# A change to a kernel

A Trainium2 kernel in raw Bass. Each change is traced through the code before it is run; then its result is given, and at the end why.

## The inputs

From the reference program:

~~~python
D_MODEL = 2048
BATCH = 1
SEQ = 256
DEPTH = 1
HEAD_DIM = 128
N_HEADS = D_MODEL // HEAD_DIM
MIX_W = N_HEADS * HEAD_DIM
A_HEADS = 3 * N_HEADS // 8
C_HEADS = N_HEADS // 4
B_HEADS = N_HEADS - A_HEADS - C_HEADS
A_W = A_HEADS * HEAD_DIM
B_W = B_HEADS * HEAD_DIM
C_W = C_HEADS * HEAD_DIM
DIL_PATTERNS = ((128, 1), (512, 4), (2048, 16))
BAND_BLK = 128
NSA_KV = 2
NSA_GROUP = B_HEADS // NSA_KV
KV_W = NSA_KV * HEAD_DIM
CMP_LEN = 32
CMP_STRIDE = 16
SLC_LEN = 64
SLC_TOPN = 8
NSA_WINDOW = 512
FORCE = 1e4
MOBA_BLK = 256
MOBA_TOPK = 3
GATHER_QBLK = 16
REL_BUCKETS = 32
REL_MAX_DIST = 1024
PEER_HEADS = 8
PEER_NKEYS = 128
PEER_EXPERTS = PEER_NKEYS * PEER_NKEYS
PEER_DQ = 256
PEER_TOPK = 16
PEER_TOKBLK = 128
PLE_DIM = 256
EPS = 1e-6
PROJ_SPLITS = (A_W, A_W, A_W, B_W, KV_W, KV_W, KV_W, KV_W, KV_W, KV_W, 3 * B_HEADS, C_W, C_W, C_W)
PROJ_COLS = sum(PROJ_SPLITS)
PROJ_BOUNDS = tuple(int(c) for c in np.cumsum(PROJ_SPLITS)[:-1])
_drawn_inputs = setup_inputs
def setup_inputs(seed: int = 0) -> dict:
    key = jax.random.key(seed)
    k = jax.random.split(key, 20)
    f32 = jnp.float32
    def nrm(kk, shape, scale):
        return jax.random.normal(kk, shape, f32) * scale
    return {
        'x': nrm(k[0], (BATCH, SEQ, D_MODEL), 1.0),
        'p': nrm(k[1], (DEPTH, BATCH, SEQ, PLE_DIM), 1.0),
        'ln_mix': 1.0 + nrm(k[2], (DEPTH, D_MODEL), 0.02),
        'w_in': nrm(k[3], (DEPTH, D_MODEL, PROJ_COLS), D_MODEL ** -0.5),
        'cmp_wk': nrm(k[4], (DEPTH, CMP_LEN, HEAD_DIM, HEAD_DIM), (CMP_LEN * HEAD_DIM) ** -0.5),
        'cmp_wv': nrm(k[5], (DEPTH, CMP_LEN, HEAD_DIM, HEAD_DIM), (CMP_LEN * HEAD_DIM) ** -0.5),
        'cmp_pos': nrm(k[6], (DEPTH, CMP_LEN, HEAD_DIM), 0.1),
        'out_norm': 1.0 + nrm(k[7], (DEPTH, MIX_W), 0.02),
        'w_out': nrm(k[8], (DEPTH, MIX_W, D_MODEL), MIX_W ** -0.5),
        'rel_bias': nrm(k[9], (REL_BUCKETS, N_HEADS), 0.5),
        'ln_ffn': 1.0 + nrm(k[10], (DEPTH, D_MODEL), 0.02),
        'peer_wq': nrm(k[11], (DEPTH, D_MODEL, PEER_HEADS * PEER_DQ), D_MODEL ** -0.5),
        'peer_keys': nrm(k[12], (DEPTH, PEER_HEADS, 2, PEER_NKEYS, PEER_DQ // 2), (PEER_DQ // 2) ** -0.5),
        'peer_u': nrm(k[13], (DEPTH, PEER_EXPERTS, D_MODEL), D_MODEL ** -0.5),
        'peer_v': nrm(k[14], (DEPTH, PEER_EXPERTS, D_MODEL), PEER_HEADS ** -0.5),
        'ln_ple': 1.0 + nrm(k[15], (DEPTH, D_MODEL), 0.02),
        'ple_gate': nrm(k[16], (DEPTH, D_MODEL, D_MODEL), D_MODEL ** -0.5),
        'ple_proj': nrm(k[17], (DEPTH, PLE_DIM, D_MODEL), PLE_DIM ** -0.5),
        'ln_final': 1.0 + nrm(k[18], (D_MODEL,), 0.02),
    }
def setup_inputs(seed=0):
    import zlib
    import numpy as np
    out = dict(_drawn_inputs(seed))
    spreads = {}
    factors = {'out_norm': 2.83, 'ln_ffn': 8.617, 'ln_ple': 64.0, 'ln_final': 8.126}
    for name, (base, spread) in spreads.items():
        noise = np.random.default_rng([zlib.crc32(name.encode()), seed]).standard_normal(out[name].shape)
        drawn = base * np.exp(spread * noise) if base else spread * noise
        out[name] = __import__('jax').numpy.asarray(drawn.astype(out[name].dtype))
    for name, factor in factors.items():
        out[name] = (out[name] * factor).astype(out[name].dtype)
    return out
~~~

## The kernel

This version passes the check below. Parts that the changes do not touch are left out, as marked.

~~~python
import math
import numpy as np
import concourse.bass as bass
from concourse import mybir
SEQ, D, HD = 256, 2048, 128
P = 128
TT = SEQ // P
KT = D // P
A_H, B_H, C_H, KV = 6, 6, 4, 2
NH = A_H + B_H + C_H
GROUP = B_H // KV
GATES = 3 * B_H
# ... lines 13 to 15 left out
PEER_H, NKEYS, TOPK = 8, 128, 16
# ... lines 17 to 31 left out
IN_ORDER = [KC // 2, VC // 2, *range(QB // 2, KC // 2), KS // 2, VS // 2, KW // 2, VW // 2,
            *[(u + 2 * n) // 2 for n in range(A_H // 2) for u in (QA, KA, VA)],
            QC // 2, KCC // 2, QC // 2 + 1, KCC // 2 + 1, VCC // 2, VCC // 2 + 1]
AT_GROUP = {g: n for n, g in enumerate(IN_ORDER)}
PLAIN_GROUPS = 3
def accumulators():
    of_chunk, last_of_group, count = [], [], 0
    for n, g in enumerate(IN_ORDER):
        apart = int(n >= PLAIN_GROUPS and g not in V_GROUPS)
        of_chunk += [count, count + apart]
        count += 1 + apart
        last_of_group.append(count)
    return of_chunk, last_of_group
ACC_OF, EVACS = accumulators()
def by_unit(j):
    return j // 2 >= PLAIN_GROUPS and IN_ORDER[j // 2] not in V_GROUPS
UNIT_ORD = {j: n for n, j in enumerate(j for j in range(2 * len(IN_ORDER)) if by_unit(j))}
Q_UNIT = [*range(QA, QA + A_H), *range(QB, QB + B_H), *range(QC, QC + C_H)]
SQ_UNIT = [*range(KA, KA + A_H), *range(KS, KS + B_H), *range(KCC, KCC + C_H)]
CHUNK_K, CHUNK_C = 8, 256
XP, XK = 4, 4
HALVED = 3
WQ_K, WQ_RING = 8, 4
WQ_PER = KT // WQ_K
WQ_AHEAD = 4
RING = 4
GRING = 8
SIDE, SIDE_FROM = 8, 4
SLOTS = PEER_H * TOPK
# ... lines 61 to 67 stand in the diff
TOKB = 4
RLEN = 384
def bias_table():
    dist = 255 - np.arange(RLEN)
    d = np.maximum(dist, 0)
    exact = BUCKETS // 2
    logd = np.log(np.maximum(d, 1).astype(np.float32) / np.float32(exact))
    large = exact + (logd / np.float32(math.log(MAX_DIST / exact)) * np.float32(BUCKETS - exact)).astype(np.int32)
    bucket = np.where(d < exact, d, np.clip(large, exact, BUCKETS - 1))
    out = np.zeros((BUCKETS + 2, NH + RLEN), np.float32)
    out[BUCKETS, :A_H] = 1.0
    out[BUCKETS + 1, A_H:NH] = 1.0
    out[bucket, NH + np.arange(RLEN)] = 1.0
    count = (dist <= 128).astype(int) + (dist % 4 == 0) + (dist % 16 == 0)
    dilated = np.where((dist >= 0) & (count > 0), np.log(np.maximum(count, 1)), NEG)
    out[BUCKETS, NH:] = dilated
    out[BUCKETS + 1, NH:] = np.where(dist >= 0, 0.0, NEG)
    return out
def calls():
    out = []
    for h in range(B_H):
        g = h // GROUP
        out.append((QB + h, KS + g, VS + g, A_H + h, A_H + h, "full", 3 * h + 1, True, False))
        out.append((QB + h, KW + g, VW + g, A_H + h, A_H + h, "full", 3 * h + 2, False, False))
        out.append((QB + h, g, g, A_H + h, A_H + h, "cmp", 3 * h, False, True))
    for h in range(A_H):
        out.append((QA + h, KA + h, VA + h, h, h, "full", None, True, True))
# ... lines 95 to 109 left out
        self.before, self.per_turn = self.n, per_turn
# ... lines 111 to 114 left out
def build(nc, x, p, ln_mix, w_in, cmp_wk, cmp_wv, cmp_pos, out_norm, w_out, rel_bias, ln_ffn,
# ... lines 116 to 120 left out
    def at(name, offset, shape, dt=fp32):
        return nc.alloc_sbuf_tensor_at(name, shape, dt, offset=base + offset)
# ... lines 123 to 129 left out
    KB = 1024
# ... lines 131 to 152 left out
    wq_ahead = [at(f"wq_ahead{r}", (72, 88, 80, 96)[r] * KB, [P, WQ_K, CHUNK_C]) for r in range(WQ_AHEAD)]
    xf = at("xf", 136 * KB, [P, KT, SEQ])
    fsq = [at(f"fsq{b}", (168 + 2 * b) * KB, [P, TT, CHUNK_C]) for b in range(4)]
    qt = at("qt", 64 * KB, [P, 4, 2, SEQ])
    keyst = at("keyst", 190 * KB, [P, 2 * PEER_H, NKEYS])
    scores = at("scores", 168 * KB, [P, TT * PEER_H, 2, NKEYS])
    keys = at("keys", 176 * KB, [P, 2 * PEER_H, HD])
    pproj = [at(f"pproj{k}", (160, 32)[k] * KB, [P, D]) for k in range(PLE // P)]
    pp_made = at("pp_made", 56 * KB, [P, TT, D])
    ptile = at("ptile", 40 * KB, [P, TT, PLE])
    ptt = at("ptt", 42 * KB, [P, PLE // P, SEQ])
    spread = at("spread", 32 * KB, [P, TT, NKEYS, P])
    rows = [at(f"rows{r}", (96 + 8 * r) * KB, [P, D]) for r in range(GRING)]
    side_row = at("side_row", 160 * KB, [P, D])
    early_rows = [at(f"early_rows{r}", (72, 88, 80)[r] * KB, [P, D]) for r in range(3)] + rows[0:5]
    step0_rows, late_rows = 2 * rows[1:5], rows[5:8] + rows[0:5]
    HOTS = [2, 4]
    o_spread = [190 * KB, 160 * KB]
    tsl = [at("tsl0", 198 * KB, [P, 3, P]), at("tsl1", 201 * KB, [P, 3, P])]
    hots = [[at(f"hots_{t}_{b}", o_spread[t] + 4 * b * KB, [P, 2, TOKB, NKEYS]) for b in range(HOTS[t])] for t in range(TT)]
    hot1 = [[pair[:, 0, :, :] for pair in hots[t]] for t in range(TT)]
    hot2 = [[pair[:, 1, :, :] for pair in hots[t]] for t in range(TT)]
    vraw = [at(f"vraw{r}", 176 * KB + 4 * VDENSE * r, [P, VDENSE]) for r in range(VRING)]
    vlo = [at(f"vlo{r}", 176 * KB + 4 * VDENSE * r, [P, VDENSE], f32r) for r in range(VRING)]
    vhi = [at(f"vhi{b}", 160 * KB + 4 * VDENSE * b, [P, VDENSE], f32r) for b in range(2)]
    vrow = [at(f"vrow{r}", 16 * KB + 4 * VGATH * r, [P, VGATH]) for r in range(5)]
    vrow += [at(f"vrow{r}", 160 * KB + 8 * VDENSE + 4 * VGATH * (r - 5), [P, VGATH]) for r in (5, 6)]
# ... lines 180 to 185 stand in the diff
    sig = [at(f"sig{b}", (152 + 2 * b) * KB, [P, TT * CHUNK_C]) for b in range(2)]
    place, cursor = placer(172 * KB)
    wg = place("wg", [P, KT, GATES])
    wghi = place("wghi", [P, KT, GATES], f32r)
    wglo = place("wglo", [P, KT, GATES], f32r)
    tabl = place("tabl", [BUCKETS + 2, NH + RLEN])
    rvec = at("rvec", 152 * KB, [NH, RLEN])
    assert cursor[0] <= 184 * KB
    place, cursor = placer(188 * KB)
    vct = place("vct", [P, KV, NCMP])
    xcmp = place("xcmp", [P, 2, CMP_LEN, KV, NCMP])
    kct = place("kct", [P, KV, NCMP])
    gates = place("gates", [P, TT, GATES])
    ksb = place("ksb", [KV * NCMP, 2, HD])
    vcm = place("vcm", [P, KV, HD])
    assert cursor[0] <= 200 * KB, cursor[0]
    place, cursor = placer(184 * KB)
    s1 = place("s1", [P, 2, NKEYS])
    s2 = place("s2", [P, 2, NKEYS])
    cand = place("cand", [P, TOPK, TOPK])
    cand2 = place("cand2", [P, TOPK, TOPK])
    pick = place("pick", [P, 2, TOPK, TOPK])
    assert cursor[0] <= 190 * KB
    place, cursor = placer(200 * KB)
    ident = place("ident", [P, P])
    ones = place("ones", [P, P])
    posn = at("posn", 200 * KB + 1024, [CMP_LEN, HD])
# ... lines 213 to 244 left out
    vidx = [place(f"vidx{r}", [P, TT, VBODY // 2], i32) for r in range(2)]
# ... lines 246 to 251 left out
    v_blocks = [slice(sum(VCOLS[:b]), sum(VCOLS[:b + 1])) for b in range(VBLK)]
# ... lines 253 to 284 left out
    TURNS_BEFORE = {s: sum(TURNS[t] for t in stages[:n]) for n, s in enumerate(stages)}
# ... lines 286 to 311 left out
    v_landed = [sem(f"v_landed{r}") for r in range(VRING)]
    chi_ready, clo_ready, vhi_ready, vlo_ready = sem("chi_ready"), sem("clo_ready"), sem("vhi_ready"), sem("vlo_ready")
    v_hi_mm, v_lo_mm = sem("v_hi_products"), sem("v_lo_products")
# ... lines 315 to 326 left out
    CALLS = calls()
# ... lines 328 to 339 left out
    for c, call in enumerate(CALLS):
        if call[7]:
            HEAD_ORD[call[4]] = len(HEAD_ORD)
    LAST = {c: call[4] for c, call in enumerate(CALLS) if call[8]}
# ... lines 344 to 354 left out
    def dots_through(s):
        return (SIDE_FROM * TOPK + (TOPK - 1) * (s - SIDE_FROM)) if not isinstance(s, int) or s >= SIDE_FROM else s * TOPK
# ... lines 357 to 363 left out
    V_TURNS = NKEYS // VBODY
    WIDE_TURNS = 3
    WIDE_BANKS = {"out": [(0, 1), (4, 5)], "gate": [(0, 1), (3, 4)]}
# ... lines 367 to 381 left out
    with block:
        @block.sync
        def _(sp):
# ... lines 385 to 392 left out
            def stream(stage, ngroups, after=None, between=None):
# ... lines 394 to 396 left out
                def turn(i, peeled, narrow=False):
                    for r in range(RING):
# ... lines 399 to 405 left out
                        if narrow:
                            sp.dma_start(raw[r][:, :, :], view[:, r % 2, :, bass.ds(col, CHUNK_C)])\
                                .then_inc(landed[r], 16)
                        else:
                            sp.dma_start(wide(raw[r]), wide_view[:, r, :, bass.ds(2 * i * CHUNK_C, 2 * CHUNK_C)])\
# ... lines 411 to 414 left out
                if stage == "gate":
                    sp.wait_ge(clo_ready, NKEYS)
# ... lines 417 to 476 left out
            def v_load(c, r):
                sp.dma_start(vraw[r % VRING][:, :], vview[:, bass.ds(c, 1), :]
                             .rearrange("q o d -> q (o d)")).then_inc(v_landed[r % VRING], 16)
            for c in range(VBODY):
                if c >= VRING:
                    sp.wait_ge(v_lo_mm, c - VRING + 1)
                v_load(c, c)
            with sp.Fori(1, V_TURNS) as i:
                for r in range(VBODY):
                    sp.wait_ge(v_lo_mm, VBODY * i + r - VRING + 1)
                    v_load(VBODY * i + r, r)
            sp.wait_ge(clo_ready, NKEYS - VRING)
# ... lines 489 to 497 left out
        def _(pool):
# ... lines 499 to 513 left out
            for n, g in enumerate((ln_ffn, ln_ple)):
                pool.dma_start(gainn[n * KT:(n + 1) * KT, :], g[0].rearrange("(k q) -> k q", q=P)).then_inc(small_in, 16)
            def split_first_lo(stage):
                pool.wait_ge(hi_ready[stage], 1)
                pool.tensor_tensor(wlo[0][:, :, :], raw[0][:, :, :], whi[0][:, :, :].bitcast(fp32), ALU.subtract)\
# ... lines 519 to 525 left out
            for kv, unit in ((0, KC), (1, VC)):
                for g in range(KV):
                    a = pr[:, unit + g, :]
                    win = bass.AP(tensor=a.tensor, offset=a.offset, ap=[a.ap[0], [1, CMP_LEN], [CMP_STRIDE, NCMP]])
# ... lines 530 to 535 left out
            tile1 = bass.AP(tensor=rdram.tensor, offset=P - 1, ap=[shift, heads, [1, SEQ]])
            tile0 = bass.AP(tensor=rdram.tensor, offset=SEQ - 1, ap=[shift, heads, [1, P]])
# ... lines 538 to 556 left out
            def unpack(s):
# ... lines 558 to 562 left out
                ps.did(pool.tensor_tensor(pick[:, :, :, :], bidxf[:, :, :, None].broadcast_to([P, 2, TOPK, TOPK]),
                                          iota[:, None, None, 0:TOPK].broadcast_to([P, 2, TOPK, TOPK]), ALU.subtract))
# ... lines 565 to 571 left out
            def name_experts(s, b):
                slots = bass.ds(s * TOPK, TOPK)
# ... lines 574 to 590 left out
            def side_fetch(s, b, row):
                pool.wait_ge(side_dotted, s - SIDE_FROM + 1)
                pool.nop(nofuse=True)
                pool.indirect_dma_start(row[:, :], None, peer_u[0],
                                        bass.IndirectOffsetOnAxis(ap=expert[b][:, SIDE:SIDE + 1], axis=0))\
# ... lines 596 to 602 left out
            def fetch(pairs, peeled, last=False, rings=2 * [late_rows], sides=2 * [None], before=None):
                for b in range(2):
# ... lines 605 to 609 left out
                    for k in range(TOPK):
                        slot = k % GRING
                        if before is not None and k in PIECES_AT:
                            side_product(s - 1, before[0], before[1], PIECES_AT.index(k))
                        if side is None or k != SIDE:
# ... lines 615 to 617 left out
                            elif side is not None:
# ... lines 619 to 624 left out
                            dst = ring[slot]
                            pool.indirect_dma_start(dst[:, :], None, peer_u[0],
                                                    bass.IndirectOffsetOnAxis(ap=expert[b][:, k:k + 1], axis=0))\
                                .then_inc(fetched[slot], 16)
                        if side is not None and k == SIDE_AT:
# ... lines 630 to 656 left out
            def v_index(i, half):
                pool.tensor_copy(vidx[half][:, :, :], by_tile[:, :, bass.ds(VBODY * i + half * VBODY // 2, VBODY // 2)])\
                    .then_inc(vidx_ready, 1)
            def v_fetch(i, half, first=False, last=False):
                idx, count = vidx[half], VBODY // 2
                c0 = VBODY * i + half * count
                pool.wait_ge(vidx_ready, 2 * i + half + 1)
                pool.nop(nofuse=True)
                for j in range(TT * count):
                    if first and j in FIRST_OVER_HOTS:
                        pool.wait_ge(hot2_ready, SPREADS)
                        pool.wait_ge(spread_sb[1], SPREADS)
                    if not first and j % TT == 0:
                        pool.wait_ge(v_used, TT * c0 + j + TT - VROWS)
                        pool.nop(nofuse=True)
                    pool.indirect_dma_start(vrow[j][:, :], None, v_gathered,
                                            bass.IndirectOffsetOnAxis(ap=idx[:, j % TT, j // TT:j // TT + 1], axis=0))\
# ... lines 674 to 677 left out
            def weigh_hots(i, m):
# ... lines 679 to 681 left out
                pool.tensor_tensor(hot2[1][m][:, :, :], hot2[1][m][:, :, :],
                                   tsl[1][:, 2, bass.ds(TOKB * q, TOKB)][:, :, None].broadcast_to([P, TOKB, NKEYS]),
# ... lines 684 to 692 left out
            v_fetch(0, 0, first=True)
            v_fetch(0, 1)
            with pool.Fori(1, V_TURNS - 1) as i:
                v_fetch(i, 0)
                v_fetch(i, 1)
            v_fetch(V_TURNS - 1, 0, last=True)
            v_fetch(V_TURNS - 1, 1, last=True)
            pool.wait_ge(clo_ready, NKEYS)
# ... lines 701 to 708 left out
        def _(act):
# ... lines 710 to 714 left out
            def half_high(c):
# ... lines 716 to 720 left out
                act.copy(whi[n % 2][:, ks, :], raw[n][:, ks, :]).then_inc(hi_ready["in"], 1)
            def split_hi(stage, turn, r, peeled):
# ... lines 723 to 725 left out
                act.copy(whi[r % 2][:, :, :], raw[r][:, :, :]).then_inc(hi_ready[stage], 1)
# ... lines 727 to 752 left out
            act.copy(zsum[0][:, 0:1], ones[:, 0:1]).then_inc(side_dotted, 1)
# ... lines 754 to 765 left out
            def gate_weights_hi():
                act.wait_ge(wg_in, 16)
                act.copy(wghi[:, :, :], wg[:, :, :]).then_inc(gate_split, 1)
# ... lines 769 to 778 left out
            def copy_low_product(j):
# ... lines 780 to 783 left out
                act.copy(pr[:, unit, :], in_bank(j)[:, SEQ:2 * SEQ]).then_inc(low_copied, 1)
# ... lines 785 to 793 left out
            def copy_pt(c):
# ... lines 795 to 798 left out
                act.copy(pts[c % 2][0:rows_, 0:w], bank[4][0:rows_, 0:w]).then_inc(s_pts, 1)
            def head_out(c):
                h = LAST[c]
                act.wait_ge(s_pv, c + 1)
                act.copy(pr[:, Q_UNIT[h], :], bank[6 + HEAD_ORD[h] % 2][:, 0:SEQ]).then_inc(s_ot, 1)
# ... lines 804 to 812 left out
            def y_high(n):
# ... lines 814 to 816 left out
                act.copy(xthi[:, a:b, :], heads(n, Q_UNIT)).then_inc(y_hi, 1)
# ... lines 818 to 868 left out
            def take_keys(n):
                act.wait_ge(kt_mm, n + 1)
                act.copy(keyst[:, 4 * n:4 * n + 4, :], bank[6 + n % 2][:, :].rearrange("p (a k) -> p a k", a=4))\
# ... lines 872 to 886 left out
            def take_queries(g):
# ... lines 888 to 890 left out
                act.copy(qt[:, g % 4, :, :], bank[g % 2][:, :].rearrange("p (u t) -> p u t", u=2)).then_inc(evac["wq"], 1)
# ... lines 892 to 904 left out
            def step_scores(s):
                act.wait_ge(s1_read, 4 * s)
                act.copy(s1[:, :, :], scores[:, bass.ds(s, 1), :, :].rearrange("p o c k -> p (o c) k"))\
                    .then_inc(s1_ready, 1)
            def copy_x(tt):
                act.copy(xps[tt][:, :], xn[:, tt, :]).then_inc(x_copied, 1)
# ... lines 911 to 917 left out
            def gelu(turn, b, side=None):
                s = 2 * turn + b
                if side is not None:
# ... lines 921 to 930 left out
            def first_tile_queries(g):
                act.wait_ge(first_queries, g + 1)
                act.copy(qt[:, g, :, 0:P], bank[g][:, 0:2 * P].rearrange("p (u t) -> p u t", u=2)).then_inc(first_sb, 1)
# ... lines 934 to 937 left out
            def second_tile_queries(g):
                act.wait_ge(mm_done["wq"], WQ_PER * (g + 1))
                act.copy(qt[:, g, :, P:SEQ], bank[3 - g][:, 0:2 * P].rearrange("p (u t) -> p u t", u=2))\
# ... lines 941 to 970 left out
            for k in range(PLE // P):
                act.wait_ge(pt2_mm, k + 1)
                act.copy(ptt[:, k, :], bank[2 + k][:, 0:SEQ]).then_inc(pt2_sb, 1)
            for n in range(8):
                act.wait_ge(pp_mm, n + 1)
                tt, cb = n // 4, n % 4
                act.copy(pp_made[:, tt, cb * 512:(cb + 1) * 512], bank[n % 2][:, :]).then_inc(pp_sb, 1)
# ... lines 978 to 982 left out
            def take_spread(tt, q, m):
                act.wait_ge(spread_mm[tt], q + 1)
                act.copy(spread[:, tt, :, bass.ds(TOKB * q, TOKB)].rearrange("p i t -> p t i"),
                         bank[SPREAD_BANK[m % HOTS[tt]]][:, :].rearrange("p (t i) -> p t i", t=TOKB)).then_inc(spread_sb[tt], 1)
            def tile0_hots(q, m, peeled):
# ... lines 988 to 990 left out
                for c in range(2):
                    for a in range(TOKB):
                        act.activation(h[c][:, a, :], iota[:, :], ACT.Abs, scale=-1.0,
                                       bias=tsl[0][:, c, bass.ds(TOKB * q + a, 1)]).then_inc(hot_dist, 1)
# ... lines 995 to 1000 left out
                for a in range(TOKB):
                    act.activation(h[1][:, a, :], h[1][:, a, :], ACT.Copy,
                                   scale=tsl[0][:, 2, bass.ds(TOKB * q + a, 1)]).then_inc(hot_ready, 1)
            def peer(i, spreading, last, first=False):
                for b in range(2):
# ... lines 1006 to 1009 left out
                    if spreading:
                        q = (2 * (i - HALF) + b) * PER_STEP
                        for m in range(PER_STEP):
                            tile0_hots(q + m, m, first and b == 0)
                            if m >= 1:
                                take_spread(0, q + m - 1, m - 1)
                        take_spread(0, q + PER_STEP - 1, PER_STEP - 1)
                    gelu(i, b, side=rows[7] if isinstance(i, int) and i == 2 else side_row)
            for i in range(2, HALF):
                peer(i, False, False)
            act.wait_ge(tsl_mm[0], 1)
            act.copy(tsl[0][:, :, :], bank[5][:, 0:3 * P].rearrange("p (a t) -> p a t", a=3)).then_inc(tsl_sb[0], 1)
            act.wait_ge(pp_out, 16)
            act.wait_ge(tsl_sb[0], 1)
            peer(HALF, True, False, first=True)
            with act.Fori(HALF + 1, PAIRS - 1) as i:
                peer(i, True, False)
            peer(PAIRS - 1, True, True)
            act.wait_ge(tsl_mm[1], 1)
            act.copy(tsl[1][:, :, :], bank[5][:, 0:3 * P].rearrange("p (a t) -> p a t", a=3)).then_inc(tsl_sb[1], 1)
            with act.Fori(0, SPREADS // 4) as i:
                for m in range(4):
                    take_spread(1, 4 * i + m, m)
            act.wait_ge(spread_sb[1], SPREADS)
            def v_halves(i, r, peeled=False):
                c = VBODY * i + r
                if not (peeled and r < 2):
                    act.wait_ge(v_lo_mm, c - 1)
                act.copy(chi[r % 2][:, :, :], spread[:, :, bass.ds(c, 1), :].rearrange("p a o t -> p a (o t)"))\
                    .then_inc(chi_ready, 1)
                act.wait_ge(v_landed[r % VRING], 16 * (VBODY // VRING * i + r // VRING + 1))
# ... lines 1041 to 1051 stand in the diff
            act.wait_ge(small_sb, 3)
            for n, blk in enumerate(T_BLOCKS):
                for j in range(2):
                    act.wait_ge(tr_done["ple"], 2 * n + j + 1)
                    for u in range(2):
                        k = 4 * blk + 2 * j + u
                        act.activation(xthi[:, k, :], bank[T_BANKS[n % 2][j]][:, u * SEQ:(u + 1) * SEQ], ACT.Copy,
                                       scale=gaint[:, 1, k:k + 1]).then_inc(tr_hi["ple"], 1)
            act.wait_ge(v_used, TT * SLOTS)
            act.wait_ge(sums_added, TT * VBLK)
            for tt in range(TT):
                act.activation(squares[:, tt, :], hres[:, tt, :], ACT.Square, accum_out=ssq[:, tt:tt + 1])\
                    .then_inc(norm_sq["ple"], 1)
            act.wait_ge(norm_root["ple"], 1)
            act.activation(rstd[:, :], ssq[:, :], ACT.Sqrt).then_inc(norm_root["ple"], 1)
            act.wait_ge(norm_done["ple"], 1)
            def group_squares(group):
                cols = bass.ds(group * CHUNK_C, CHUNK_C)
                for tt in range(TT):
                    act.activation(squares[:, tt, cols], hres[:, tt, cols], ACT.Square,
                                   accum_out=ssqs[:, tt, bass.ds(group, 1)]).then_inc(ple_sq, 1)
            def sigmoid_out(group, parity):
                act.wait_ge(mm_done["gate"], products_for(group))
                first = isinstance(group, int) and group == 0
                if not first:
                    act.wait_ge(ple_added, group)
                for tt in range(TT):
                    cols = slice(tt * CHUNK_C, (tt + 1) * CHUNK_C)
                    act.activation(sig[parity][:, cols], group_sum("gate", group)[:, tt, :], ACT.Sigmoid, scale=rstd[:, tt:tt + 1])\
                        .then_inc(evac["gate"], 1)
                if not first:
# ... lines 1083 to 1107 left out
        def _(dve):
# ... lines 1109 to 1113 left out
            def take_lo(c):
                for k in range(c * XK, (c + 1) * XK):
                    dve.wait_ge(tr_hi["mix"], k + 1)
                    dve.scalar_tensor_tensor(out=xtlo[:, k, :], in0=xraw[:, k, :], scalar=gmix[:, k:k + 1],
                                             in1=xthi[:, k, :].bitcast(fp32), op0=ALU.mult, op1=ALU.subtract)\
                        .then_inc(tr_lo["mix"], 1)
            def half_low(c):
# ... lines 1121 to 1123 left out
                dve.tensor_tensor(wlo[n % 2][:, ks, :], raw[n][:, ks, :], whi[n % 2][:, ks, :].bitcast(fp32), ALU.subtract)\
# ... lines 1125 to 1161 left out
            def small_copies():
# ... lines 1163 to 1170 left out
                dve.tensor_tensor(wglo[:, :, :], wg[:, :, :], wghi[:, :, :].bitcast(fp32), ALU.subtract)\
                    .then_inc(gate_split, 1)
            def in_lo(n):
                dve.wait_ge(hi_ready["in"], in_split(n + 1))
                dve.tensor_tensor(wlo[n % 2][:, :, :], raw[n % RING][:, :, :], whi[n % 2][:, :, :].bitcast(fp32),
                                  ALU.subtract).then_inc(lo_ready["in"], 1)
# ... lines 1177 to 1195 left out
            def normalise(c):
# ... lines 1197 to 1201 left out
                if gate is not None:
# ... lines 1203 to 1225 left out
            def y_both(n):
# ... lines 1227 to 1231 left out
                dve.tensor_tensor(xtlo[:, a:b, :], heads(n, Q_UNIT), xthi[:, a:b, :].bitcast(fp32),
                                  ALU.subtract).then_inc(y_lo, 1)
            def y_low(n):
                a, b = GROUPS[n]
                dve.wait_ge(y_hi, (2, 1).index(n) + 1)
                dve.tensor_tensor(xtlo[:, a:b, :], heads(n, Q_UNIT), xthi[:, a:b, :].bitcast(fp32),
                                  ALU.subtract).then_inc(y_lo, 1)
            def out_lo(j):
                dve.wait_ge(hi_ready["out"], j + 1)
                dve.tensor_tensor(wlo[j % 2][:, :, :], raw[j % RING][:, :, :], whi[j % 2][:, :, :].bitcast(fp32),
                                  ALU.subtract).then_inc(lo_ready["out"], 1)
            dve.wait_ge(const_ready, 4)
            for j in range(IN_CHUNKS):
# ... lines 1245 to 1281 left out
                if j == CMP_TR_AT[0]:
                    dve.wait_ge(cmp_tr, 1)
                    for kv, dst in enumerate((kct, vct)):
                        dve.tensor_copy(dst[:, :, :], bank[4][:, kv * P:kv * P + KV * NCMP]
# ... lines 1286 to 1305 left out
            def add_mixer(group, parity):
                dve.wait_ge(mm_done["out"], products_for(group))
                if isinstance(group, int) and group == 0:
                    dve.wait_ge(x_in, 32)
                cols = bass.ds(group * CHUNK_C, CHUNK_C)
# ... lines 1311 to 1363 left out
            def tile1_hots(i, m, peeled):
# ... lines 1365 to 1367 left out
                dve.tensor_tensor(hots[1][m][:, :, :, :], iotap[:, None, None, :].broadcast_to([P, 2, TOKB, NKEYS]),
                                  tsl[1][:, 0:2, bass.ds(TOKB * q, TOKB)][:, :, :, None]
                                  .broadcast_to([P, 2, TOKB, NKEYS]), ALU.is_equal).then_inc(hot2_ready, 1)
            def coefficients(s, b):
# ... lines 1372 to 1375 left out
                dve.scalar_tensor_tensor(out=slot_coef[:, bass.ds(s * TOPK, TOPK)], in0=gel[b][:, :],
                                         scalar=gsum[b][:, :], in1=gexp[b][:, :], op0=ALU.mult, op1=ALU.mult)\
                    .then_inc(coef_ready, 1)
            def peer_step(turn, b, tt, first=False, last=False, ring=late_rows):
                s = 2 * turn + b
                side = not isinstance(s, int) or s >= SIDE_FROM
                for k in range(TOPK):
# ... lines 1383 to 1389 left out
                    if k == 4 and not first:
# ... lines 1391 to 1448 left out
            peer_step(0, 0, 0, first=True, ring=step0_rows)
# ... lines 1450 to 1466 left out
            dve.wait_ge(eaten, dots_through(PEER_STEPS))
            st.did(dve.tensor_copy(iotap[:, :], iota[:, :]))
            st.wait()
            dve.wait_ge(tsl_sb[1], 1)
            for m in range(4):
                tile1_hots(0, m, True)
            with dve.Fori(1, SPREADS // 4) as i:
                for m in range(4):
                    tile1_hots(i, m, False)
            dve.wait_ge(spread_sb[1], SPREADS)
            def use_v_row(i, r, tt, peeled):
                n = TT * r + tt
                dve.wait_ge(fetched[n % VROWS], 16 * (U_FETCHES[n % VROWS] + TT * VBODY // VROWS * i + n // VROWS + 1))
                if not (peeled and r == 0):
                    dve.wait_ge(v_used, TT * VBODY * i + n - TT + 1)
                dve.scalar_tensor_tensor(out=hres[:, tt, 0:VGATH], in0=vrow[n % VROWS][:, :],
                                         scalar=slot_coef[:, bass.ds(VBODY * i + r + tt * SLOTS, 1)],
                                         in1=hres[:, tt, 0:VGATH], op0=ALU.mult, op1=ALU.add).then_inc(v_used, 1)
            def v_lows(i, r, peeled=False):
                c = VBODY * i + r
                dve.wait_ge(chi_ready, c + 1)
                if not (peeled and r < 2):
                    dve.wait_ge(v_hi_mm, c - 1)
                dve.tensor_tensor(clo[r % 2][:, :, :], spread[:, :, bass.ds(c, 1), :].rearrange("p a o t -> p a (o t)"),
                                  chi[r % 2][:, :, :].bitcast(fp32), ALU.subtract).then_inc(clo_ready, 1)
                use_v_row(i, r, 0, peeled)
                dve.wait_ge(vhi_ready, c + 1)
# ... lines 1494 to 1504 stand in the diff
                    cols = hres[:, tt, VGATH + v_blocks[b].start:VGATH + v_blocks[b].stop]
                    dve.tensor_tensor(cols, cols, bank[tt * VBLK + VBLK - 1 - b][:, 0:VCOLS[b]], ALU.add)\
                        .then_inc(sums_added, 1)
            dve.wait_ge(small_sb, 3)
            for n, blk in enumerate(T_BLOCKS):
                for j in range(2):
                    for u in range(2):
                        k = 4 * blk + 2 * j + u
                        dve.wait_ge(tr_hi["ple"], 4 * n + 2 * j + 2)
                        dve.scalar_tensor_tensor(out=xtlo[:, k, :], in0=bank[T_BANKS[n % 2][j]][:, u * SEQ:(u + 1) * SEQ],
                                                 scalar=gaint[:, 1, k:k + 1], in1=xthi[:, k, :].bitcast(fp32),
                                                 op0=ALU.mult, op1=ALU.subtract).then_inc(tr_lo["ple"], 1)
            def ple_root():
                dve.wait_ge(norm_sq["ple"], TT)
                dve.tensor_scalar(ssq[:, :], ssq[:, :], 1.0 / D, EPS, ALU.mult, ALU.add).then_inc(norm_root["ple"], 1)
                dve.wait_ge(norm_root["ple"], 2)
                dve.reciprocal(rstd[:, :], rstd[:, :]).then_inc(norm_done["ple"], 1)
            def add_ple(group, parity):
                dve.wait_ge(evac["gate"], TT * group + TT)
                cols = bass.ds(group * CHUNK_C, CHUNK_C)
                g = sig[parity][:, :].rearrange("p (t c) -> p t c", t=TT)
                st.did(dve.tensor_tensor(g, g, pp[:, :, cols], ALU.mult))
                st.wait()
                dve.tensor_tensor(hres[:, :, cols], hres[:, :, cols], g, ALU.add).then_inc(ple_added, 1)
            def run_gate():
                stage = "gate"
                def split_lo(i, r):
                    dve.wait_ge(hi_ready[stage], RING * i + r + 1)
                    dve.tensor_tensor(wlo[r % 2][:, :, :], raw[r][:, :, :], whi[r % 2][:, :, :].bitcast(fp32),
                                      ALU.subtract).then_inc(lo_ready[stage], 1)
# ... lines 1535 to 1582 left out
        def _(pe):
            def wide_chunk(stage, i, r):
# ... lines 1585 to 1589 left out
                hi, lo = wide(whi[r % 2]), wide(wlo[r % 2])
                for k in range(CHUNK_K // 2):
                    kk = r * CHUNK_K // 2 + k
                    for u in range(TT):
                        cols = slice(u * P, (u + 1) * P)
                        dst = bank[WIDE_BANKS[stage][i % 2][u]][:, :]
                        parts = [(xthi[:, kk, cols], hi[:, k, :]), (xthi[:, kk, cols], lo[:, k, :]),
                                 (xtlo[:, kk, cols], hi[:, k, :])]
                        for n, (a, b) in enumerate(parts):
                            last = pe.matmul(dst, a, b, start=kk == 0 and n == 0, stop=kk == KT - 1 and n == 2)
                last.then_inc(mm_done[stage], 1)
            def chunk(stage, i, r):
# ... lines 1602 to 1605 left out
                for k in range(CHUNK_K):
                    kk = r % 2 * CHUNK_K + k
                    for u in range(2):
# ... lines 1609 to 1611 left out
                        hi, lo = whi[r % 2], wlo[r % 2]
                        dst = acc[:, u * SEQ:(u + 1) * SEQ]
                        parts = [(xthi[:, kk, cols], hi[:, k, :]), (xthi[:, kk, cols], lo[:, k, :]),
                                 (xtlo[:, kk, cols], hi[:, k, :])]
                        for n, (a, b) in enumerate(parts):
                            last = pe.matmul(dst, a, b, start=start and n == 0, stop=stop and n == 2,
# ... lines 1618 to 1635 left out
            def in_chunk(j):
                n, half = j // 2, j % 2
                g, acc, hi, lo = IN_ORDER[n], in_bank(j), whi[j % 2], wlo[j % 2]
# ... lines 1639 to 1644 left out
                if by_unit(j):
                    hi, lo = unit_weights(hi), unit_weights(lo)
                    for k in range(KT):
                        pe.matmul(acc.rearrange("p (a t) -> p a t", a=2), hi[:, k, :], xt2[:, :, k, :], start=k == 0,
                                  stop=False, skip_group_check=True)
                        last = pe.matmul(acc[:, 0:SEQ], lo[:, k, :], xthi[:, k, :], start=False, stop=k == KT - 1,
# ... lines 1651 to 1653 left out
                for k in range(CHUNK_K):
# ... lines 1655 to 1661 left out
                    for u in range(2):
                        cols = slice(u * P, (u + 1) * P)
                        if g in V_GROUPS:
                            parts = [(xthi[:, kk, cols], hi[:, k, :]), (xthi[:, kk, cols], lo[:, k, :]),
                                     (xtlo[:, kk, cols], hi[:, k, :])]
                        else:
                            parts = [(hi[:, k, cols], xthi[:, kk, :]), (hi[:, k, cols], xtlo[:, kk, :]),
                                     (lo[:, k, cols], xthi[:, kk, :])]
                        for m, (a, b) in enumerate(parts):
# ... lines 1671 to 1674 left out
            def gate_products():
                pe.wait_ge(gate_split, 2)
                pe.wait_ge(r_made, 2)
                for k in range(KT):
                    for n, (a, b) in enumerate([(wghi, xthi), (wghi, xtlo), (wglo, xthi)]):
# ... lines 1680 to 1726 left out
            def score(c):
# ... lines 1728 to 1730 left out
                dst = bank[2 + c % 2]
# ... lines 1732 to 1736 left out
                if kind == "full":
                    pe.matmul(dst[:, 0:P], pr[:, q, 0:P], pr[:, k, 0:P], start=True, stop=True)
                    last = pe.matmul(dst[:, P:RLEN], pr[:, q, P:SEQ], pr[:, k, :], start=True, stop=True)
                else:
                    pe.matmul(dst[:, 0:NCMP0], pr[:, q, 0:P], kct[:, k, 0:NCMP0], start=True, stop=True)
                    last = pe.matmul(dst[:, NCMP0:NCMP0 + NCMP], pr[:, q, P:SEQ], kct[:, k, :], start=True, stop=True)
                last.then_inc(s_score, 1)
            def transpose_probs(c):
# ... lines 1745 to 1748 left out
                dst, pr_ = bank[4], pb[c % 3]
                if kind == "full":
                    for n in range(3):
                        last = pe.transpose(dst[:, n * P:(n + 1) * P], pr_[:, n * P:(n + 1) * P], ident[:, :])
                else:
                    pe.transpose(dst[0:NCMP0, 0:P], pr_[:, 0:NCMP0], ident[:, :])
                    last = pe.transpose(dst[0:NCMP, P:SEQ], pr_[:, NCMP0:NCMP0 + NCMP], ident[:, :])
                last.then_inc(s_pt, 1)
            def values(c):
                _, _, v, _, h, kind, _, first, final = CALLS[c]
# ... lines 1759 to 1764 left out
                if first and n >= 2:
                    pe.wait_ge(s_ot, n - 1)
                dst, pt = bank[6 + n % 2], pts[c % 2]
                if kind == "full":
                    pe.matmul(dst[:, 0:SEQ], pr[:, v, 0:P], pt[:, 0:SEQ], start=first, stop=False,
                              skip_group_check=True)
                    last = pe.matmul(dst[:, P:SEQ], pr[:, v, P:SEQ], pt[:, SEQ:RLEN], start=False, stop=final,
                                     skip_group_check=True)
                else:
                    pe.matmul(dst[:, 0:P], vcm[0:NCMP0, v, :], pt[0:NCMP0, 0:P], start=False, stop=False,
                              skip_group_check=True)
                    last = pe.matmul(dst[:, P:SEQ], vcm[0:NCMP, v, :], pt[0:NCMP, P:SEQ], start=False, stop=final,
# ... lines 1777 to 1922 left out
                                     pproj[k][:, cb * 512:(cb + 1) * 512], start=k == 0, stop=k == PLE // P - 1)
                last.then_inc(pp_mm, 1)
            def transpose_slots(tt):
                pe.wait_ge(coef_ready, (tt + 1) * PEER_H)
                cols = slice(tt * SLOTS, (tt + 1) * SLOTS)
                for a, src in enumerate((slot_idx[:, 0, cols], slot_idx[:, 1, cols], slot_coef[:, cols])):
                    last = pe.transpose(bank[5][:, a * P:(a + 1) * P], src, ident[:, :])
                last.then_inc(tsl_mm[tt], 1)
            def spread_group(tt, i, m, peeled):
                q = HOTS[tt] * i + m
                if tt == 0:
                    pe.wait_ge(hot_ready, (TOKB + 1) * (q + 1))
                else:
                    pe.wait_ge(hot2_ready, q + 1)
                    pe.wait_ge(weighted, q + 1)
                if not peeled:
                    pe.wait_ge(spread_sb[tt], q + 1 - HOTS[tt])
                for a in range(TOKB):
                    last = pe.matmul(bank[SPREAD_BANK[m]][:, a * P:(a + 1) * P], hot2[tt][m][:, a, :],
                                     hot1[tt][m][:, a, :], start=True, stop=True)
                last.then_inc(spread_mm[tt], 1)
            for tt in range(TT):
                transpose_slots(tt)
                for m in range(HOTS[tt]):
                    spread_group(tt, 0, m, True)
                with pe.Fori(1, SPREADS // HOTS[tt]) as i:
                    for m in range(HOTS[tt]):
# ... lines 1950 to 1972 stand in the diff
            for r in range(VBODY):
                v_products(0, r, first=r == 0)
            with pe.Fori(1, V_TURNS - 1) as i:
                for r in range(VBODY):
                    v_products(i, r)
            for r in range(VBODY - 1):
                v_products(V_TURNS - 1, r)
            pe.wait_ge(vhi_ready, NKEYS)
# ... lines 1981 to 1991 stand in the diff
                if n == 0:
                    pe.wait_ge(v_used, TT * SLOTS)
                else:
                    pe.wait_ge(sums_added, TT * n)
                if n >= 2:
                    pe.wait_ge(tr_lo["ple"], 4 * (n - 1))
                for j in range(2):
                    for u in range(2):
                        k = 4 * blk + 2 * j + u
                        for tt in range(TT):
                            last = pe.transpose(bank[T_BANKS[n % 2][j]][:, u * SEQ + tt * P:u * SEQ + (tt + 1) * P],
                                                hres[:, tt, k * P:(k + 1) * P], ident[:, :])
                    last.then_inc(tr_done["ple"], 1)
            pe.wait_ge(sums_added, TT * VBLK)
            pe.wait_ge(tr_lo["ple"], KT // 2)
            for i in range(WIDE_TURNS):
                for r in range(RING):
                    wide_chunk("gate", i, r)
            for r in range(2):
                chunk("gate", WIDE_TURNS, r)
            for half in range(2):
                pe.wait_ge(lo_ready["gate"], RING * WIDE_TURNS + 3 + half)
                for u in range(TT):
                    for k in range(CHUNK_K):
                        for a, b in ((xthi, whi), (xthi, wlo), (xtlo, whi)):
                            last = pe.matmul(bank[4 + u][:, 0:SEQ], a[:, half * CHUNK_K + k, u * P:(u + 1) * P],
                                             b[half][:, k, :], start=half == 0 and k == 0 and a is xthi and b is whi,
                                             stop=half == 1 and k == CHUNK_K - 1 and a is xtlo)
# ... lines 2020 to 2059 left out
~~~

## The check

Each version is built for the chip and then run in the instruction-level simulator with its race detector on. The run must end, and the outputs must be finite and agree with the reference within bounds. A version can fail by a data race, a semaphore race, a deadlock, NaN or inf, wrong values, a read of memory that it has not written, or a refusal by the build. The simulator fills memory that was never written with NaN and refuses most reads of bytes that still belong to an earlier tile. The race detector takes semaphore waits and drains, with what follows from them, as order. Queue order serves between TensorE's matmuls and transposes, except in the row-tile case below; on another engine it does not order a compute instruction's write after an earlier compute instruction's read, whatever the distance. It also counts as data races, when nothing orders them, two engines on one PSUM bank and 32-partition quadrant, reads included; two matmuls from different row tiles of one tiling mode into one bank and quadrant; and two Pool instructions in which different Q7 cores both read or both write the same 16 partitions, the cores being counted from each operand's start partition. A wait on an engine's compute instruction covers its earlier compute instructions. Most reads of SBUF or PSUM bytes last written under another tensor's name are refused, padding included.

## Change 1, to the kernel above

~~~diff
--- before.py
+++ after.py
@@ -61,7 +61,7 @@
 VBLK = 3
 VGATH = 768
 VDENSE = D - VGATH
-VCOLS = [512, 512, 256]
+VCOLS = [448, 448, 384]
 VRING = 4
 VROWS = 8
 VBODY = 8
@@ -180,6 +180,8 @@
     o_halves = 176 * KB + 4 * VRING * VDENSE
     chi = [at(f"chi{b}", o_halves + b * KB, [P, TT, P], f32r) for b in range(2)]
     clo = [at(f"clo{b}", o_halves + (2 + b) * KB, [P, TT, P], f32r) for b in range(2)]
+    chi_pair = [at(f"chi_pair{b}", (32 + 2 * b) * KB, [P, TT, 2, P], f32r) for b in range(2)]
+    clo_pair = [at(f"clo_pair{b}", (96 + 2 * b) * KB, [P, TT, 2, P], f32r) for b in range(2)]
     assert 8 * VDENSE + 8 * VGATH <= 16 * KB and 4 * VRING * VDENSE + 4 * KB <= 24 * KB and 20 * VGATH <= 16 * KB
     pp = at("pp", 136 * KB, [P, TT, D])
     squares = at("squares", 160 * KB, [P, TT, D])
@@ -1041,11 +1043,22 @@
                 if not (peeled and r < 2):
                     act.wait_ge(v_hi_mm, c - 1)
                 act.copy(vhi[r % 2][:, :], vraw[r % VRING][:, :]).then_inc(vhi_ready, 1)
+            def chi_of_pair(i, r):
+                c = VBODY * i + r
+                act.wait_ge(v_lo_mm, c - 2)
+                act.copy(chi_pair[r // 2 % 2][:, :, :, :], spread[:, :, bass.ds(c, 2), :]).then_inc(chi_ready, 2)
+            def high_rows(i, r):
+                c = VBODY * i + r
+                act.wait_ge(v_landed[r % VRING], 16 * (VBODY // VRING * i + r // VRING + 1))
+                act.wait_ge(v_hi_mm, c - 1)
+                act.copy(vhi[r % 2][:, :], vraw[r % VRING][:, :]).then_inc(vhi_ready, 1)
             for r in range(VBODY):
                 v_halves(0, r, True)
             with act.Fori(1, V_TURNS) as i:
-                for r in range(VBODY):
-                    v_halves(i, r)
+                for r in range(0, VBODY, 2):
+                    chi_of_pair(i, r)
+                    high_rows(i, r)
+                    high_rows(i, r + 1)
             act.wait_ge(clo_ready, NKEYS)
             for r in range(2):
                 split_hi("gate", 0, r, True)
@@ -1494,11 +1507,26 @@
                 dve.tensor_tensor(vlo[r % VRING][:, :], vraw[r % VRING][:, :], vhi[r % 2][:, :].bitcast(fp32),
                                   ALU.subtract).then_inc(vlo_ready, 1)
                 use_v_row(i, r, 1, peeled)
+            def low_rows(i, r):
+                c = VBODY * i + r
+                use_v_row(i, r, 0, False)
+                dve.wait_ge(vhi_ready, c + 1)
+                dve.tensor_tensor(vlo[r % VRING][:, :], vraw[r % VRING][:, :], vhi[r % 2][:, :].bitcast(fp32),
+                                  ALU.subtract).then_inc(vlo_ready, 1)
+                use_v_row(i, r, 1, False)
+            def clo_of_pair(i, r):
+                c = VBODY * i + r
+                dve.wait_ge(chi_ready, c + 2)
+                dve.wait_ge(v_hi_mm, c - 2)
+                dve.tensor_tensor(clo_pair[r // 2 % 2][:, :, :, :], spread[:, :, bass.ds(c, 2), :],
+                                  chi_pair[r // 2 % 2][:, :, :, :].bitcast(fp32), ALU.subtract).then_inc(clo_ready, 2)
             for r in range(VBODY):
                 v_lows(0, r, True)
             with dve.Fori(1, V_TURNS) as i:
-                for r in range(VBODY):
-                    v_lows(i, r)
+                for r in range(0, VBODY, 2):
+                    clo_of_pair(i, r)
+                    low_rows(i, r)
+                    low_rows(i, r + 1)
             for b in range(VBLK):
                 for tt in range(TT):
                     dve.wait_ge(v_final, TT * b + tt + 1)
@@ -1950,23 +1978,28 @@
                         spread_group(tt, i, m, False)
             def v_block(tt, b):
                 return bank[tt * VBLK + VBLK - 1 - b][:, 0:VCOLS[b]], v_blocks[b]
+            def halves_of(i, r):
+                if isinstance(i, int) and i == 0:
+                    return chi[r % 2][:, :, :], clo[r % 2][:, :, :]
+                return chi_pair[r // 2 % 2][:, :, r % 2, :], clo_pair[r // 2 % 2][:, :, r % 2, :]
             def v_products(i, r, first=False):
                 c = VBODY * i + r
+                hi, lo = halves_of(i, r)
                 pe.wait_ge(vhi_ready, c + 1)
-                for x in (chi[r % 2], clo[r % 2]):
-                    if x is clo[r % 2]:
+                for x in (hi, lo):
+                    if x is lo:
                         pe.wait_ge(clo_ready, c + 1)
                     for tt in range(TT):
                         for b in range(VBLK):
                             dst, cols = v_block(tt, b)
-                            last = pe.matmul(dst, x[:, tt, :], vhi[r % 2][:, cols], start=first and x is chi[0],
+                            last = pe.matmul(dst, x[:, tt, :], vhi[r % 2][:, cols], start=first and x is hi,
                                              stop=False, skip_group_check=True)
                 last.then_inc(v_hi_mm, 1)
                 pe.wait_ge(vlo_ready, c + 1)
                 for tt in range(TT):
                     for b in range(VBLK):
                         dst, cols = v_block(tt, b)
-                        last = pe.matmul(dst, chi[r % 2][:, tt, :], vlo[r % VRING][:, cols], start=False, stop=False,
+                        last = pe.matmul(dst, hi[:, tt, :], vlo[r % VRING][:, cols], start=False, stop=False,
                                          skip_group_check=True)
                 last.then_inc(v_lo_mm, 1)
             pe.wait_ge(spread_sb[1], SPREADS)
@@ -1981,11 +2014,12 @@
             pe.wait_ge(clo_ready, NKEYS)
             pe.wait_ge(vlo_ready, NKEYS)
             r = VBODY - 1
+            hi, lo = halves_of(V_TURNS - 1, r)
             for b in range(VBLK):
                 for tt in range(TT):
                     dst, cols = v_block(tt, b)
-                    for n, (x, v) in enumerate(((chi, vhi[r % 2]), (clo, vhi[r % 2]), (chi, vlo[r % VRING]))):
-                        last = pe.matmul(dst, x[r % 2][:, tt, :], v[:, cols], start=False, stop=n == 2,
+                    for n, (x, v) in enumerate(((hi, vhi[r % 2]), (lo, vhi[r % 2]), (hi, vlo[r % VRING]))):
+                        last = pe.matmul(dst, x[:, tt, :], v[:, cols], start=False, stop=n == 2,
                                          skip_group_check=True)
                     last.then_inc(v_final, 1)
             for n, blk in enumerate(T_BLOCKS):
~~~

### Trace

1. The hunks, in order.
- `VCOLS` goes from 512/512/256 to 448/448/384: widths of the dense PSUM blocks (banks 0 to 5) and the `hres` columns they feed.
- New `chi_pair` (32 and 34 KB) and `clo_pair` (96 and 98 KB), each `[P, TT, 2, P]`, f32r.
- ACT, turns 1 and up: `chi_of_pair` and two `high_rows` replace two `v_halves`. Touches `chi_pair`, `vhi`, `chi_ready` (by 2), `vhi_ready`, and waits on `v_lo_mm`, `v_hi_mm`, `v_landed`.
- DVE, turns 1 and up: `clo_of_pair` and two `low_rows` replace two `v_lows`. Touches `clo_pair`, `vlo`, `clo_ready` (by 2), `vlo_ready`, `v_used`.
- PE: `halves_of` picks the old halves for turn 0 and the pairs afterwards; the start test becomes `x is hi`.
- PE, last row: `hi`, `lo` from `halves_of(V_TURNS - 1, r)`.

2. Widths. 448+448+384 = 1280 = `VDENSE` = 2048-768. The widest block is 448 fp32, 1792 bytes, inside one 2 KiB bank. `v_block` gives banks 2, 1, 0 for tile 0 and 5, 4, 3 for tile 1, so the six groups keep separate banks.
Does an earlier `hres` transpose now read columns not yet summed? With 512-column blocks taken as 0, 1, 2, 3 (the `T_BLOCKS` line is left out, but the old waits fit this order), n=1 needs columns to 1024 after two sums and n=2 to 1536 after four. The new sums reach 768+448 = 1216 and 1664. Both suffice.

3. Addresses. `spread` is `[P, 2, 128, 128]` fp32 at 32 KB: 128 KiB, 512 bytes per row, tile 1 from 96 KB. Each pair buffer is 2*2*128*4 = 2 KiB. So `chi_pair[0]` lies on tile 0 rows 0 to 3, `chi_pair[1]` on rows 4 to 7, and `clo_pair` likewise on tile 1. Turn 0 consumes rows 0 to 7 through the old `chi` and `clo`; turns 1 to 15 read rows 8 to 127. No live `spread` row is destroyed, provided turn 0's readers have finished.

4. Are those readers finished when the pairs are first written? At c=8, `act.wait_ge(v_lo_mm, c - 2)` is 6: products of rows 0 to 5 are complete, and PE passed `clo_ready` for them. That covers the DVE reads of rows 0 to 3 and, through `chi_ready`, ACT's own reads. At c=10 the wait is 8, covering rows 4 to 7. On DVE, `dve.wait_ge(v_hi_mm, c - 2)` is 6 and then 8, with `chi_ready` at c+2, covering the same readers. The overlay is ordered.

5. Reuse of the pair slots. The slot written for rows c, c+1 last held c-4, c-3. For `chi_pair`, `v_lo_mm` >= c-2 means the low products of row c-3 are done, and PE had passed `clo_ready` for that pair, so DVE's read is done too. For `clo_pair`, whose last reader is the high group, `v_hi_mm` >= c-2 is exact. At c=64: both waits are 62, the slot's old rows are 60 and 61, count 62. At c=126: wait 124, rows 122 and 123. Ordered.

6. `vhi`. ACT writes `vhi[r % 2]` for row c; the slot held row c-2. It has two readers: PE in the high products, and DVE in `dve.tensor_tensor(vlo[r % VRING][:, :], vraw[r % VRING][:, :], vhi[r % 2][:, :].bitcast(fp32)`. Old code ordered PE with `act.wait_ge(v_hi_mm, c - 1)`, and DVE with the earlier `act.wait_ge(v_lo_mm, c - 1)` in front of `chi`: low products of row c-2 imply `vlo_ready` >= c-1, so DVE had read `vhi` of row c-2. Does the new code still carry that second order?

7. Take c=8, the first pair. ACT passes `v_lo_mm` >= 6, hence `vlo_ready` >= 6, which covers DVE's `vlo` for rows 0 to 5. `high_rows` then waits `v_landed` for row 8 and `v_hi_mm` >= 7. The latter means the high group of row 6 is complete. Before that group PE waited only `vhi_ready` >= 7, `clo_ready` >= 7 and, for row 5, `vlo_ready` >= 6. DVE issues `clo` of row 6 before `use_v_row` and before `vlo` of row 6, so `clo_ready` = 7 says nothing about that subtraction. ACT may write row 8 into `vhi[0]` while DVE still has to read row 6 from it.

8. Could the landing of row 8 supply the order? SP issues row 8 after `sp.wait_ge(v_lo_mm, VBODY * i + r - VRING + 1)`, which is 5. That is weaker. ACT's own `chi_ready` and `vhi_ready` are increments, not waits. Nothing else stands between `chi_of_pair` and the copy.

9. The odd row: `high_rows(1, 1)`, c=9, waits `v_hi_mm` >= 8. The high group of row 7 follows PE's low products of row 6, so `vlo_ready` >= 7 holds, but DVE's read of `vhi[1]` for row 7 needs 8. It is open as well. For c=64: `v_lo_mm` >= 62 and `v_hi_mm` >= 63 cover `vlo` to row 61; the reader is row 62. For c=126: covered to row 123 by the first wait, reader row 124. The gap recurs in every pair. DVE can be late in practice, since `use_v_row` waits for a gathered row before the `vhi` read. The Trainium skill's architecture page says engines run in parallel and synchronise only through semaphores.

10. Remaining places. `vlo[r % VRING]` rewrites `vraw` in place after `vhi_ready` c+1, so ACT's read is done; the DMA refill waits on `v_lo_mm`. `chi_ready` and `clo_ready` each have one incrementing engine and reach 8+15*8 = 128 = `NKEYS`. An increment of 2 on a compute instruction goes beyond the overview's "compute semaphores by 1"; whether the builder refuses it is not shown.

11. Deadlock. `chi_of_pair` at c needs products to row c-3; `high_rows` at c+1 needs the high group of row c-1, whose `clo` belongs to the preceding pair. DVE's `clo_of_pair` needs `chi_ready` at c+2, from ACT's `chi_of_pair` of the same pair, and the high group of row c-3. Every wait points backwards.

12. PE operands. `hi[:, tt, :]` is `[P, 128]`, contiguous, f32r. `halves_of` returns `chi`, `clo` for literal 0, pairs for the loop register and for 15. `start=first and x is hi` starts each of six banks once.

13. Tail. ACT's first gate `whi` writes wait only `clo_ready` >= 128, while PE may still read the pairs. The offsets of `whi`, `wlo` and `raw` are left out, so overlap is unsettled.

14. Weighing. Pair storage, counts and columns close. The fault met first is in the first new pair: ACT's write of `vhi` for row 8 against DVE's read for row 6, unordered once `v_lo_mm` >= c-1 was loosened to the pair's c-2. The missing order is independent of the schedule. A refusal of the increment of 2 is a lesser possibility. The forecast is a data race.

Verdict before the run: it fails with a data race (chance of passing: 5 in 100).

### Result

The version failed with a data race.

~~~text
RaceCondition: Single-core race (core 0)
WRITE(vhi0_129) without proper synchronization with prior op READ(vhi0_129) which is DVE instruction #1040, but this WRITE is only synchronized with DVE instructions through #1038.
Prior Instruction I-6989 : DVE TensorTensor wait:S[vhi_ready]>=7 out=[dt.float32r@vlo2_127_set:[[1280, 128], [1, 1280]]] in=[dt.float32@vraw2_123_set:[[1280, 128], [1, 1280]], dt.float32@vhi0_129_set:[[1280, 128], [1, 1280]]] op=AluOpType.subtract  update:S[vlo_ready]++1
Current Instruction I-4921 : ACT TensorCopy wait:S[v_hi_products]>=R[Activation_tmp_4918] out=[dt.float32r@vhi0_129_set:[[1280, 128], [1, 1280]]] in=[dt.float32@vraw0_121_set:[[1280, 128], [1, 1280]]]  update:S[vhi_ready]++1
~~~

## Trying a fix

Step 7 found this: DVE #1040, waiting `vhi_ready` >= 7, is row 6's `vlo2` subtraction reading `vhi0`; ACT's write is row 8's copy, synchronized only through #1038. `high_rows` must wait for `vlo_ready` >= c-1, which also closes step 9's odd row without tightening `chi_of_pair`.

~~~diff
--- before.py
+++ after.py
@@ -1050,4 +1050,5 @@
             def high_rows(i, r):
                 c = VBODY * i + r
+                act.wait_ge(vlo_ready, c - 1)
                 act.wait_ge(v_landed[r % VRING], 16 * (VBODY // VRING * i + r // VRING + 1))
                 act.wait_ge(v_hi_mm, c - 1)
~~~

`vlo_ready` >= c-1 counts DVE's subtraction for row c-2, the slot's previous row, while `v_hi_mm` still covers PE. At c=8 and 9 the counts are 7 and 8; both subtractions precede `clo_of_pair` for row 8, so no cycle forms. The build accepted the increments of 2. The remaining risk is a left-out gate buffer overlapping the pairs before PE's last row finishes; a pass is more likely. Chance of passing: 77 in 100.

The patched version passed the check.

The pass confirms that the added wait orders ACT's `vhi` copies after DVE's subtractions in both rows of each pair; the patched version was not run on a chip. The patch cures the fault and keeps the paired halves and the new widths. It gives up only ACT's freedom to run ahead of the subtraction of row c-2, which was never safe. `act.wait_ge(v_landed[...])` and `act.wait_ge(v_hi_mm, c - 1)` stay as they were. The forecast's remaining risk guessed at left-out gate buffers; the run reported no fault there.

## Why change 1 failed

The deciding rule comes from the code's waits and the message: a wait covers only what it implies. Before the change, `act.wait_ge(v_lo_mm, c - 1)` stood before every `chi` copy but those of rows 0 and 1, and through PE's own wait on `vlo_ready` it protected the `vhi` slot as well.

A chip could be harmed too: by the Trainium skill's architecture page, engines synchronise only through semaphores, so a late DVE would subtract another row's high half. No chip run shows it.

The trace in hindsight. The forecast was right, by the right cause. Steps 6, 7 and 9 decided it, and they hold: `vhi` has two readers, and the remaining waits leave DVE's uncovered in both rows of a pair.

The patched version settles step 10's doubt about the increment of 2 and step 13's about the gate's `whi` writes, for the build and the simulator only; its pass also agrees with the closures of steps 4, 5 and 11. Step 2 guessed the order of `T_BLOCKS`, and step 13 left its question open because the offsets are left out. Its statement that the first gate `whi` writes "wait only" on `clo_ready` is not shown either: the lines of `split_hi` in front of its copy are left out and may hold further waits.

To carry over. When a change merges per-row waits into one wait per pair, list every reader of each ring slot still written per row, and recompute for both rows which of those reads the remaining waits imply; a loosened wait may have guarded a second buffer on another engine.
